# A change to a kernel

A Trainium2 kernel in Tile. Each change is traced through the code before it is run; then its result is given, and at the end why.

## The inputs

From the reference program:

~~~python
D_MODEL = 1024
BATCH = 1
SEQ = 256
DEPTH = 2
GRID_W = 64
CTX_LEN = 256
HEAD_DIM = 64
N_Q_HEADS = 8
N_KV_HEADS = 2
ATTN_WIDTH = N_Q_HEADS * HEAD_DIM
KV_WIDTH = 2 * N_KV_HEADS * HEAD_DIM
CONV_CH = D_MODEL - ATTN_WIDTH
CONF_K = 31
ROPE_AXIS_DIM = HEAD_DIM // 2
ROPE_THETA = 10000.0
Q_BLOCK = 128
EVEN_IN = ATTN_WIDTH + KV_WIDTH + 2 * CONV_CH
SC_K = 3
N_EXPERTS = 16
EC_CAPACITY = 2
EXPERT_FF = 1024
N_MOD = 6
EPS = 1e-6
N_EVEN = (DEPTH + 1) // 2
N_ODD = DEPTH // 2
DEPTH_2 = 1
CHUNK = 64
MEM_LEN = 256
MIX_WIDTH = D_MODEL
FOX_WIDTH = MIX_WIDTH // 2
FOX_HEAD_DIM = 64
FOX_HEADS = FOX_WIDTH // FOX_HEAD_DIM
GLA_WIDTH = MIX_WIDTH - FOX_WIDTH
GLA_HEADS = 4
GLA_VALUE_DIM = GLA_WIDTH // GLA_HEADS
GLA_KEY_DIM = GLA_VALUE_DIM // 2
GLA_KEY_WIDTH = GLA_HEADS * GLA_KEY_DIM
GLA_GATE_RANK = 16
GLA_TAU = 16.0
XATTN_HEADS = 4
XATTN_HEAD_DIM = D_MODEL // XATTN_HEADS
D_FF = 4 * D_MODEL
IN_WIDTH = sum(IN_SIZES)
_drawn_inputs = setup_inputs
def setup_inputs(seed=0):
    out = dict(first_inputs(seed))
    for name, value in second_inputs(seed + 1).items():
        if name != "x":
            out[name + "_2"] = value
    return out
def setup_inputs(seed=0):
    import zlib
    import numpy as np
    out = dict(_drawn_inputs(seed))
    spreads = {}
    factors = {'ev_q_g': 8.0,
     'ev_k_g': 8.0,
     'ev_conv_b': 6.248,
     'ev_ln_b': 8.0,
     'norm_mix_g_2': 3.071,
     'fox_b_f_2': 16.399,
     'fox_q_norm_g_2': 8.0,
     'fox_k_norm_g_2': 8.0,
     'gla_b_gate_2': 8.0,
     'gla_out_norm_g_2': 7.753,
     'norm_xattn_g_2': 8.0,
     'norm_mem_g_2': 8.0,
     'xattn_q_norm_g_2': 8.0,
     'xattn_k_norm_g_2': 8.0,
     'norm_mlp_g_2': 11.577}
    for name, (base, spread) in spreads.items():
        noise = np.random.default_rng([zlib.crc32(name.encode()), seed]).standard_normal(out[name].shape)
        drawn = base * np.exp(spread * noise) if base else spread * noise
        out[name] = jnp.asarray(drawn.astype(out[name].dtype))
    for name, factor in factors.items():
        out[name] = (out[name] * factor).astype(out[name].dtype)
    return out
~~~

## The kernel

This version passes the check below. Parts that the changes do not touch are left out, as marked.

~~~python
import math
from contextlib import ExitStack
import numpy as np
import concourse.bass as bass
import concourse.tile as tile
from concourse import mybir
# ... lines 7 to 12 stand in the diff
PSUM = bass.MemoryType.PSUM
D = 1024
T = 256
KB = 8
NE = 16
CAP = 32
EPS = 1e-6
# ... lines 20 to 53 stand in the diff
    put("U", i[:, None] <= i[None, :])
    put("Uc", (i[:, None] <= i[None, :]) & same)
    put("Us", (i[:, None] > i[None, :]) & same)
    put("ones", 1.0)
    put("inv512", 1.0 / 512)
    put("chunk", (i[:, None] // 64) == np.arange(2)[None, :])
    put("iota", np.arange(1, 33)[None, :])
    put("causal", np.where(i[None, :] > i[:, None], -1e30, 0.0))
    t = np.arange(T)
# ... lines 63 to 73 stand in the diff
    PE, ACT, DVE, POOL = nc.tensor, nc.scalar, nc.vector, nc.gpsimd
    def sbuf(stack, name, **kw):
        return stack.enter_context(tc.tile_pool(name=name, bufs=1, reuse_waits="tile", **kw))
    keep = sbuf(ctx, "keep")
    ring = sbuf(ctx, "ring")
    psum = ctx.enter_context(tc.tile_pool(name="psum", bufs=1, space=PSUM))
    def bank(name="pb"):
        return psum.tile([128, 512], F32, name=name, tag="b", bufs=8)
    def wload(*parts):
        w = ring.tile([128, 4096], F32, name="w", tag="w", bufs=NW)
        for (dst, src) in parts:
            nc.sync.dma_start(dst(w), src)
        return w
    def wcols(src, c0, n):
        return wload((lambda w: w[:, :KB * n].rearrange("p (k c) -> p k c", k=KB),
                      src.rearrange("(k p) c -> p k c", p=128)[:, :, c0:c0 + n]))
# ... lines 90 to 117 stand in the diff
        z = w.shape[1] // n
        (k, v), = dims.items()
        return [w[:, i * z:(i + 1) * z].rearrange("p (k c) -> p k c", k=v) for i in range(n)]
    def mm(o, L, R, start, stop):
        ps = [(a, b) for a in range(len(L)) for b in range(len(R)) if a + b < 2]
        for i, (a, b) in enumerate(ps):
            PE.matmul(o, L[a], R[b], start=start and i == 0, stop=stop and i == len(ps) - 1)
    def sl(X, *idx):
        return [x[(slice(None),) + idx] for x in X]
    def put(X, idx, src, scale):
        if scale is None:
            ACT.activation(X[0][idx], src, AF.Copy)
            DVE.tensor_tensor(X[1][idx], src, X[0][idx].bitcast(F32), op=OP.subtract)
        else:
            ACT.activation(X[0][idx], src, AF.Copy, scale=scale)
            DVE.scalar_tensor_tensor(X[1][idx], src, scale, X[0][idx].bitcast(F32), op0=OP.mult, op1=OP.subtract)
    def operand(X, x, t, gain, ks=range(KB)):
        n = min(4, len(ks) // 2)
        ps = [bank() for i in range(n)]
        for i, k in enumerate(ks):
            PE.transpose(ps[i % n][:, i // n * 128:i // n * 128 + 128], x[:, t, k * 128:k * 128 + 128], ident)
        for i, k in enumerate(ks):
            put(X, (slice(None), k, slice(t * 128, t * 128 + 128)), ps[i % n][:, i // n * 128:i // n * 128 + 128],
# ... lines 141 to 143 left out
    def rstd(pool, ss, n, inv, name="rs", tag=None):
        ms, y, t = (pool.tile([128, n], F32, name=name + x, tag=tag or name + x, bufs=6 if tag else 2) for x in "myt")
        DVE.tensor_scalar(ms, ss, inv, EPS, op0=OP.mult, op1=OP.add)
        ACT.activation(t, ms, AF.Ln)
        ACT.activation(y, t, AF.Exp, scale=-0.5)
        DVE.tensor_tensor(t, y, y, op=OP.mult)
        DVE.scalar_tensor_tensor(t, t, -0.5, ms, op0=OP.mult, op1=OP.mult)
        DVE.scalar_tensor_tensor(y, t, 1.5, y, op0=OP.add, op1=OP.mult)
        return y
    def row_rstd(pool, x, t, scr=None, name="rr"):
        ss = pool.tile([128, 2], F32, name=name + "s", tag=name + "s", bufs=2)
        if scr is not None:
            ACT.activation(scr, x[:, t], AF.Square, accum_out=ss[:, 0:1])
        else:
            for n in range(2):
# ... lines 159 to 166 stand in the diff
    csil = mod.tile([128, KB, 32], F32, name="csil")
    adaT = [mod.tile([128, 48], F32, name=f"adaT{i}") for i in range(2)]
    ctxT = mod.tile([128, 16], F32, name="ctxT")
    m5 = mod.tile([128, 512], F32, name="m5")
    m2 = mod.tile([128, D], F32, name="m2")
    class Ada:
        def __init__(self, l, r):
            self.l, self.r, self.p = l, r, None
            self.w = [wload((lambda w: w[:, :].rearrange("p (k c) -> p k c", k=2),
                             A["ada_w"][l, q * 256:q * 256 + 256, r * 2048:r * 2048 + 2048]
# ... lines 177 to 194 left out
        def cols(self):
# ... lines 196 to 217 left out
        DVE.scalar_tensor_tensor(a, scale, 1.0, g, op0=OP.add, op1=OP.mult)
        return a
    class Pre:
        def __init__(self):
# ... lines 222 to 246 left out
            cv = self.gT = pool.tile([128, 4, T], F32, name="cv")
# ... lines 248 to 253 left out
            POOL.memset(gp[:, :, 271:286], 0.0)
# ... lines 255 to 258 left out
            def turned(src):
                ps = []
                for q in range(0, KB, 2):
                    p = bank()
                    for a in range(2):
                        for t in range(2):
                            PE.transpose(p[:, a * T + t * 128:a * T + t * 128 + 128],
                                         src[:, t, (q + a) * 128:(q + a) * 128 + 128], ident)
                    ps.append(p)
                return ps
            def modulated(dst, ps, g, b):
                for k in range(KB):
                    o = ps[k // 2][:, (k % 2) * T:(k % 2) * T + T]
                    if k % 2:
                        DVE.tensor_scalar(dst[:, k, :], o, g[:, k:k + 1], b[:, k:k + 1], op0=OP.mult, op1=OP.add)
                    else:
                        ACT.activation(dst[:, k, :], o, AF.Identity, bias=b[:, k:k + 1], scale=g[:, k:k + 1])
# ... lines 276 to 282 stand in the diff
                    gcos, gsin = (m5[:, 256 + 128 * i:384 + 128 * i].rearrange("p (t d) -> p t d", t=2) for i in range(2))
                else:
                    gcos, gsin = (pool.tile([128, 2, 64], F32, name=nm + i) for i in "cs")
                for t in range(2):
                    for f in range(2):
                        DVE.tensor_tensor(gcos[:, t, 32 * f:32 * f + 32], cosv[:, t, :], g[:, 32 * f:32 * f + 32],
                                          op=OP.mult)
                    DVE.tensor_tensor(gsin[:, t, 0:32], nsin[:, t, :], g[:, 32:64], op=OP.mult)
                    DVE.tensor_tensor(gsin[:, t, 32:64], sinv[:, t, :], g[:, 0:32], op=OP.mult)
# ... lines 292 to 295 left out
            r00.cols()
            ga = gain(pool, col("n1g", 0, 8), adaT[0][:, 8:16], "ga")
            gc = gain(pool, col("n1g", 0, 8), ctxT[:, 8:16], "gc")
            modulated(hnT, ps, ga, adaT[0])
            def conv(i):
                o = cv[:, i, :]
                for j in range(31):
                    w = col("conv_w", 31 * i + j, 1)
                    if j == 0:
                        DVE.tensor_scalar(o, gp[:, i, 0:T], w, col("conv_b", i, 1), op0=OP.mult, op1=OP.add)
# ... lines 306 to 311 left out
                POOL.tensor_copy(o, col("conv_b", i, 1).to_broadcast([128, T]))
                for j in range(31):
                    POOL.tensor_tensor(x, gp[:, i, j:j + T], col("conv_w", 31 * i + j, 1).to_broadcast([128, T]),
                                       op=OP.mult)
# ... lines 316 to 341 left out
            def heads_ss(src, n, o):
                sq = b2("sq")
# ... lines 344 to 353 left out
            def rope(x, nh, t, nm, o):
                gcos, gsin = rot[nm]
                tmp = b2("tmp")[:, :nh * 64]
                xv, tv, ov = (a.rearrange("p (h d) -> p h d", d=64) for a in (x, tmp, o))
# ... lines 358 to 395 left out
            ps = turned(cx)
# ... lines 397 to 424 left out
            L = {}
            def scores(u):
                t, j = u // 4, u % 4
                ps = [bank() for g in range(2)]
                for g in range(2):
                    PE.matmul(ps[g], qT[64 * g:64 * g + 64, j, t * 128:t * 128 + 128], kT[64 * g:64 * g + 64, :],
                              start=True, stop=True)
                st = pool.tile([128, 4], F32, name="st", tag="st", bufs=4)
                L[u] = []
                for g in range(2):
                    P = b2("P")
                    DVE.tensor_reduce(st[:, g:g + 1], ps[g], axis=AX.X, op=OP.max)
                    DVE.tensor_scalar(st[:, 2 + g:3 + g], st[:, g:g + 1], -0.125, None, op0=OP.mult)
                    ACT.activation(P, ps[g], AF.Exp, bias=st[:, 2 + g:3 + g], scale=0.125,
                                   accum_out=ssum[t][:, 4 * g + j:4 * g + j + 1])
                    L[u].append(P)
            def turn(u):
# ... lines 442 to 447 left out
            def values(u):
                t, j = u // 4, u % 4
                if j == 0:
                    po[t] = bank()
                for g in range(2):
                    o = (4 * g + j) * 64
                    for q in range(4):
                        PE.matmul(po[t][:, o:o + 64], L[u][g][:, q * 128:q * 128 + 128], v[:, q, 64 * g:64 * g + 64],
                                  start=q == 0, stop=q == 3)
            def o_norm(t):
# ... lines 458 to 460 left out
                DVE.tensor_tensor(o.rearrange("p (h d) -> p h d", d=64), fi[:, :, None].to_broadcast([128, 8, 64]),
                                  po[t][:, :].rearrange("p (h d) -> p h d", d=64), op=OP.mult)
                return o
            def o_turn(t, o):
                p = bank()
                for j in range(4):
                    PE.transpose(p[:, j * 128:j * 128 + 128], o[:, j * 128:j * 128 + 128], ident)
                ACT.activation(oT[:, :, t * 128:t * 128 + 128], p[:, :].rearrange("p (j c) -> p j c", j=4), AF.Copy)
# ... lines 469 to 475 stand in the diff
                pv = bank()
# ... lines 477 to 483 stand in the diff
            def ln_act():
                for i in range(4):
                    ACT.activation(cv[:, i, :], cv[:, i, :], AF.Silu, bias=col("ln_b", i, 1), scale=col("ln_g", i, 1))
                exp_ln()
            scores(0)
            r01.mm(3)
            r01.rows()
            scores(1)
            r01.cols()
            r01.m2()
            fills = [lambda q=q: r02.mm(q) for q in range(4)] + [lambda q=q: r10.mm(q) for q in range(4)]
            for u in range(8):
                turn(u)
                if u > 1:
                    fills.pop(0)()
                values(u)
# ... lines 500 to 526 left out
        def add(self, t, n):
# ... lines 528 to 531 left out
    def moe(l, W, fill, between={}):
        with ExitStack() as s:
# ... lines 534 to 543 left out
            pb = bank()
# ... lines 545 to 569 left out
            pr = right.enter_context(tc.tile_pool(name=f"moe{l}r", bufs=1, reuse_waits="tile", side="right"))
# ... lines 571 to 575 left out
            def turn(t, q):
# ... lines 577 to 588 left out
            L = pr.tile([128, 2, NE], F32, name="L")
# ... lines 590 to 617 left out
            st = pr.tile([128, 6], F32, name="mst")
# ... lines 619 to 623 left out
            DVE.tensor_reduce(st[:, 2:4], aff, axis=AX.X, op=OP.add)
            DVE.reciprocal(st[:, 4:6], st[:, 2:4])
            DVE.tensor_tensor(aff, aff, st[:, 4:6, None].to_broadcast([128, 2, NE]), op=OP.mult)
            p = bank()
            for t in range(2):
                PE.transpose(p[0:NE, t * 128:t * 128 + 128], aff[:, t, :], ident)
            filler()
            low(0, slice(0, 512))
            aT = pr.tile([NE, T], F32, name="aT")
            m8 = pr.tile([NE, 8], F32, name="m8")
            src = p[0:NE, :T]
            for i in range(CAP // 8):
# ... lines 636 to 639 left out
            p = bank()
            for t in range(2):
                PE.transpose(p[:, t * NE:t * NE + NE], aT[:, t * 128:t * 128 + 128], ident[0:NE, 0:NE])
            filler()
            low(0, slice(512, 1024))
# ... lines 645 to 653 stand in the diff
            DVE.tensor_tensor(key.rearrange("p t e -> p (t e)"), msk.rearrange("p t e -> p (t e)"),
# ... lines 655 to 661 stand in the diff
                c = slice(256 * half, 256 * half + 256)
                for k in range(KB):
                    p = bank()
                    for i, (x, t) in enumerate(((xh, 0), (xl, 0), (xh, 1), (xl, 1))):
                        PE.matmul(p[:, :256], x[:, t, k * 128:k * 128 + 128], oh[:, t, c], start=i == 0, stop=i == 3)
                    if k % 2 == 0:
                        ACT.activation(xg[:, k, c], p[:, :256], AF.Identity, bias=B2[:, k:k + 1], scale=A2[:, k:k + 1])
                    else:
                        DVE.tensor_scalar(xg[:, k, c], p[:, :256], A2[:, k:k + 1], B2[:, k:k + 1],
                                          op0=OP.mult, op1=OP.add)
            gather(0)
            acc = [[bank(), bank()] for t in range(2)]
            for e in range(NE):
                g4 = [None] * 2
                u4 = [None] * 2
                for q in range(2):
                    g4[q] = wrows(A["moe_w_gate"][l, e], q * 512)
                    u4[q] = wrows(A["moe_w_up"][l, e], q * 512)
                d4 = [wrows(A["moe_w_down"][l, e], q * 512) for q in range(2)]
# ... lines 681 to 731 left out
    class Mem:
# ... lines 733 to 740 left out
        def turn(self):
            g, mx, mT = col("mem_g"), self.mx, self.mT
            for t in range(2):
                for q in range(0, KB, 4):
# ... lines 745 to 747 left out
                    for a in range(4):
# ... lines 749 to 751 left out
                        else:
                            ACT.activation(mT[:, q + a, t * 128:t * 128 + 128], p[:, a * 128:a * 128 + 128], AF.Copy,
                                           scale=g[:, q + a:q + a + 1])
# ... lines 755 to 765 left out
        def chunk(self, c):
# ... lines 767 to 773 left out
        def keys(self):
# ... lines 775 to 777 left out
            sq = mod.tile([128, 256], F32, name="ksq")
# ... lines 779 to 787 left out
            for t in range(2):
                for q in range(0, KB, 4):
# ... lines 790 to 792 left out
                    pv = p[:, :].rearrange("p (a b c) -> p a b c", a=2, b=2)
                    for b in range(2):
                        ACT.activation(M["KT"][:, q + b:q + 4:2, t * 128:t * 128 + 128], pv[:, :, b, :], AF.Copy,
                                       scale=g[:, b:b + 1])
    class Mid:
        def __init__(self):
# ... lines 799 to 858 left out
            def use(i, nm):
                p = ps[nm]
                bias = pool.tile([128, 1], F32, name="bias" + nm, tag="bias" + nm, bufs=2)
# ... lines 862 to 908 left out
        def add(self, t, n):
# ... lines 910 to 939 left out
    def new_pieces(pool, n):
        pieces.clear()
        for i in range(n):
            pieces.append([pool.tile([128, 1024], FR, name=f"w{x}{i}")[:, :] for x in ("h", "l")])
# ... lines 944 to 946 left out
    def post():
        x = h
        top = ExitStack()
        small = sbuf(top, "psmall")
# ... lines 951 to 954 left out
        s6, scr = (ring.tile([128, 4096], F32, name="s", tag="w", bufs=NW) for i in range(2))
        wsm = s6[:, 2048:3072]
        nc.sync.dma_start(wsm, A["w_small"])
        fg = scr[:, 3072:4096]
        nc.sync.dma_start(fg, A["fg"])
        ck = Chunk(X, wi, 512)
        gmix = small.tile([128, KB], F32, name="gmix")
        DVE.tensor_tensor(gmix, col("fin_g"), col("mix_g"), op=OP.mult)
        mx = ExitStack()
        mp = sbuf(mx, "mixp")
        new_pieces(sbuf(mx, "pw"), 4)
        cq.split(0, eng=POOL)
        fv, gv, sr, on = views(scr, 4, k=2)
        hf = [z.rearrange("p t c -> p (t c)") for z in (sr, gv)]
        junk = fv.rearrange("p t c -> p (t c)")
        POOL.tensor_tensor(hf[1], h[:, 1], fg, op=OP.mult)
        s5 = slot()
        slot_pieces()
        xr = s5[:, 0:1024].rearrange("p (t c) -> p t c", t=2)
        fqT, fkT = [s5[:, i * 1024:i * 1024 + 1024].rearrange("p (j c) -> p j c", j=4) for i in (1, 2)]
        qdT, kdT = [s5[:, 3072 + i * 512:3584 + i * 512].rearrange("p (b c) -> p b c", b=2) for i in range(2)]
# ... lines 976 to 983 stand in the diff
        cq.split(1)
        ss = small.tile([128, 2], F32, name="s1")
        s2 = small.tile([128, 2], F32, name="s2")
        ACT.activation(junk, h[:, 0], AF.Square, accum_out=ss[:, 0:1])
        ACT.activation(junk, h[:, 1], AF.Square, accum_out=ss[:, 1:2])
        ACT.activation(junk, hf[1], AF.Square, accum_out=s2[:, 1:2])
        ACT.activation(junk, hf[0], AF.Square, accum_out=s2[:, 0:1])
        r1 = rstd(small, ss, 2, 1.0 / D, "rp1")
        DVE.tensor_tensor(s2, s2, r1, op=OP.mult)
        DVE.tensor_tensor(s2, s2, r1, op=OP.mult)
        r2 = rstd(small, s2, 2, 1.0 / D, "rp2")
        f = small.tile([128, 2, 4], F32, name="f")
# ... lines 996 to 1000 left out
        for e in range(2):
            POOL.memset(Am[e], 0.0)
        ck.split(0, (0,))
        fs = [f[:, t, :] for t in range(2)]
        def fox_use(c, t, name):
            p = c.p[t]
            ss = mp.tile([128, 8], F32, name=name + "ss", tag="fss", bufs=2)
            sq = mp.tile([128, 512], F32, name="foxsq", tag="foxsq", bufs=1)
# ... lines 1009 to 1036 left out
        for k in range(KB):
            mm(pg[:, :T], sl(wsv, slice(k * 128, k * 128 + 128)), sl(X, k), k == 0, k == KB - 1)
        ck.mm(0, 0)
        pf = bank()
        for t in range(2):
            PE.transpose(pf[:, t * 128:t * 128 + 128], fs[t][:, 0:1].to_broadcast([128, 128]), ident)
        fr = mp.tile([128, T], F32, name="fr", tag="fP", bufs=2)
        ACT.activation(fr, pf[:, :T], AF.Copy)
        gT = mp.tile([128, T], F32, name="gatesT", tag="fPT", bufs=2)
# ... lines 1046 to 1048 left out
        fox_T(0, col("fox_qg"), 0.125, fqT)
        ck.mm(1, 0)
        DVE.tensor_scalar(gT[0:8], gT[0:8], col("fox_b")[0:8], None, op0=OP.add)
        log_sigmoid(fr[0:8], gT[0:8], 8, T)
        pgl = [bank() for t in range(2)]
        for t in range(2):
            PE.matmul(pgl[t][:, :256], gT[32:48, t * 128:t * 128 + 128], row("gate2")[32:48, :], start=True, stop=True)
        cg.split(0)
        ck.mm(0, 1)
        fox_T(1, col("fox_qg"), 0.125, fqT)
# ... lines 1059 to 1066 stand in the diff
            log_sigmoid(gl[:, t, :], glx, 128, 256)
            DVE.tensor_scalar(gl[:, t, :], gl[:, t, :], 1.0 / GLA_TAU, None, op0=OP.mult)
# ... lines 1069 to 1079 stand in the diff
        cg.mm(1, 0)
# ... lines 1081 to 1088 stand in the diff
            ACT.activation(e2, pb[:, 0:256], AF.Exp, scale=-1.0)
            es.append((e1, e2))
        cg.mm(0, 1)
        cv.split(0)
        fox_T(0, col("fox_kg"), 1.0, fkT)
        pd = bank()
# ... lines 1095 to 1101 stand in the diff
        fox_T(1, col("fox_kg"), 1.0, fkT)
        cw = Chunk(X, wi, 2056)
        def gla_use(t):
            pq, (e1, e2) = cg.p[t], es[t]
            DVE.scalar_tensor_tensor(qd[:, t, :], pq[:, 0:256], fs[t][:, 2:3], e1[:, 0:256], op0=OP.mult, op1=OP.mult)
            DVE.scalar_tensor_tensor(kd[:, t, :], pq[:, 256:512], fs[t][:, 0:1], e2, op0=OP.mult, op1=OP.mult)
            DVE.scalar_tensor_tensor(k2[:, t, :], pq[:, 256:512], fs[t][:, 0:1], e1[:, 256:512],
                                     op0=OP.mult, op1=OP.mult)
        def gla_T(src, dst):
            p = bank()
            for b in range(2):
                for t in range(2):
                    PE.transpose(p[:, b * T + t * 128:b * T + t * 128 + 128], src[:, t, b * 128:b * 128 + 128], ident)
            ACT.activation(dst.rearrange("p b c -> p (b c)"), p, AF.Copy)
        def scaled(c, dst, t, func=AF.Copy):
            ACT.activation(dst[:, t, :], c.p[t], func, scale=fs[t][:, 0:1])
        gla_use(0)
        cv.mm(0, 0)
        cv.split(1)
        gla_use(1)
        for t in range(2):
            ACT.activation(x[:, t], h[:, t], AF.Copy, scale=fs[t][:, 3:4])
        cv.mm(1, 0)
        gla_T(qd, qdT)
        gla_T(kd, kdT)
        cv.mm(0, 1)
# ... lines 1128 to 1130 left out
        cv.mm(1, 1)
        cr = Chunk(X, wi, 2584)
        mixT = views(slot(FR), 2, k=KB)
        scaled(cv, fv, 0)
        scaled(cv, fv, 1)
        class Fox:
# ... lines 1137 to 1163 stand in the diff
                    PE.transpose(pt[:, q * 128:q * 128 + 128], self.P[:, q * 128:q * 128 + 128], ident)
                self.PT = mp.tile([128, 512], F32, name="fPT", tag="fPT", bufs=2)
                ACT.activation(self.PT, pt, AF.Copy)
            def values(self):
                t, n = self.t, self.n
                for a in range(self.nh):
                    hd = 2 * (self.g + a) + self.e
# ... lines 1171 to 1176 stand in the diff
            DVE.tensor_tensor(xr[:, t, :].rearrange("p (h d) -> p h d", d=64), fi[:, :, None].to_broadcast([128, 8, 64]),
                              po[t][:, :].rearrange("p (h d) -> p h d", d=64), op=OP.mult)
        def fox_mix(t):
            p = bank()
            for j in range(4):
# ... lines 1182 to 1196 stand in the diff
                r0 = 64 * (n % 2)
                for b in range(2):
                    for e in range(2):
                        hd = 2 * b + e
                        PE.matmul(pS[64 * e:64 * e + 64, b * 128:b * 128 + 128],
                                  k2[r0:r0 + 64, n // 2, hd * 64:hd * 64 + 64],
                                  gv[r0:r0 + 64, n // 2, hd * 128:hd * 128 + 128], start=True, stop=True)
                if n == 0:
                    DVE.tensor_copy(S[:, 0].rearrange("p b v -> p (b v)"), pS[:, :256])
                else:
                    for b in range(2):
                        DVE.scalar_tensor_tensor(S[:, n, b, :], S[:, n - 1, b, :], dec[:, b, n:n + 1],
                                                 pS[:, b * 128:b * 128 + 128], op0=OP.mult, op1=OP.add)
        oss = mp.tile([128, 2, 4], F32, name="oss")
        def gla_o(e):
            pz = bank()
            for b in range(2):
                hd = 2 * b + e
                for t in range(2):
                    o = (b * 2 + t) * 128
                    PE.matmul(pz[:, o:o + 128], Am[e][:, b * 2 + t, :], gv[:, t, hd * 128:hd * 128 + 128],
                              start=True, stop=True)
                    for c in range(2):
                        n = 2 * t + c
                        if n:
                            PE.matmul(pz[64 * c:64 * c + 64, o:o + 128],
                                      qdT[64 * e:64 * e + 64, b, n * 64:n * 64 + 64], S[64 * e:64 * e + 64, n - 1, b, :],
                                      start=False, stop=True, skip_group_check=True)
            osq = mp.tile([128, 512], F32, name="osq", tag="foxsq", bufs=1)
            ACT.activation(osq, pz, AF.Square)
            ov = on.rearrange("p t (b e d) -> p t b e d", b=2, e=2)
            DVE.tensor_copy(ov[:, :, :, e, :], pz[:, :].rearrange("p (b t d) -> p t b d", b=2, t=2))
            DVE.tensor_reduce(oss.rearrange("p t (b e) -> p b t e", b=2)[:, :, :, e],
                              osq.rearrange("p (b t d) -> p b t d", b=2, t=2), axis=AX.X, op=OP.add)
        og = col("gla_og")
        def gla_norm():
            r = rstd(mp, oss.rearrange("p t e -> p (t e)"), 8, 1.0 / 128, "ro")
            for t in range(2):
                ov = on[:, t, :].rearrange("p (h d) -> p h d", d=128)
                DVE.tensor_tensor(ov, ov, r[:, 4 * t:4 * t + 4, None].to_broadcast([128, 4, 128]), op=OP.mult)
                POOL.tensor_tensor(on[:, t, :], on[:, t, :], sr[:, t, :], op=OP.mult)
        def gla_mix(t):
            ps = [bank() for i in range(2)]
            for j in range(4):
                PE.transpose(ps[j % 2][:, j // 2 * 128:j // 2 * 128 + 128], on[:, t, j * 128:j * 128 + 128], ident)
            for j in range(4):
                put(mixT, (slice(None), 4 + j, slice(t * 128, t * 128 + 128)),
# ... lines 1244 to 1286 stand in the diff
        exp_ln()
# ... lines 1288 to 1296 stand in the diff
        fox_mix(1)
        gla_mix(0)
        co[1].mm(0, 0)
        co[0].split(1)
        co[0].mm(1, 0)
        gla_mix(1)
        co[1].mm(1, 0)
        def add_x(c, t, n):
            xv = x[:, t, n * 512:n * 512 + 512]
            DVE.tensor_tensor(xv, xv, c.p[t], op=OP.add)
# ... lines 1307 to 1344 left out
        def q_use(n, t):
            p = cq[n].p[t]
            ss = mp.tile([128, 2], F32, name="xss", tag="xss", bufs=2)
            sq = mp.tile([128, 512], F32, name="xsq", tag="foxsq", bufs=1)
# ... lines 1349 to 1357 left out
        def q_T(n, t):
# ... lines 1359 to 1361 left out
            pv = p[:, :].rearrange("p (a b c) -> p a b c", a=2, b=2)
            for b in range(2):
                ACT.activation(qT[:, 4 * n + b:4 * n + 4:2, t * 128:t * 128 + 128], pv[:, :, b, :], AF.Copy,
                               scale=xg2[:, b:b + 1])
        def x_scores(n, t):
            p = bank()
            for a in range(2):
                hd = 2 * n + a
# ... lines 1370 to 1372 left out
            st = mp.tile([128, 8], F32, name="xst", tag="fst", bufs=2)
            P = mp.tile([128, 2, T], F32, name="xP", tag="fP", bufs=2)
            pv = p[:, :].rearrange("p (a c) -> p a c", a=2)
# ... lines 1376 to 1451 left out
        UU = {}
        def up(b):
# ... lines 1454 to 1458 left out
            us = UU[b] = [uu[a][b % 2] for a in range(2)]
# ... lines 1460 to 1491 left out
    def main():
        M["stack"] = ExitStack()
        W = Pre()
        r = W.r11
        moe(0, W, [lambda: r.mm(0), lambda: r.mm(1), lambda: r.mm(2), lambda: r.mm(3), r.rows, r.cols, r.m2])
# ... lines 1497 to 1499 left out
        moe(1, W, [m.turn] + halves,
            {2: lambda: m.chunk(1), 4: m.store, 5: lambda: m.chunk(2), 6: lambda: m.chunk(3), 7: m.keys})
        mods.close()
# ... lines 1503 to 1507 left out
        "w1": "mlp_w1_2", "w2": "mlp_w2_2"}
def layout(inputs):
    I = {k: np.asarray(v) for k, v in inputs.items()}
    g = {k: np.ascontiguousarray(I[v]) for k, v in _BIG.items()}
    for k in ("ev_w_in", "ev_w_out", "sc_w_in", "sc_w_out"):
        g[k] = np.ascontiguousarray(I[k][0])
# ... lines 1514 to 1524 stand in the diff
    put("c_ctx", vec(I["c_ctx"]))
    put("n1g", vec(I["norm1_g"]))
    put("n2g", vec(I["norm2_g"]))
    put("conv_w", I["ev_conv_w"][0].reshape(31, 4, 128).transpose(2, 1, 0).reshape(128, 124))
    put("conv_b", vec(I["ev_conv_b"]))
    put("ln_g", vec(I["ev_ln_g"]))
    put("ln_b", vec(I["ev_ln_b"]))
    put("sc_conv", I["sc_conv_w"][0].reshape(3, 8, 128).transpose(2, 1, 0).reshape(128, 24))
    wr = np.zeros((2, 8, 128, 32), np.float32)
    wr[..., :NE] = I["moe_w_r"].reshape(2, 8, 128, NE)
    put("w_r", wr.transpose(2, 0, 1, 3).reshape(128, 512))
    put("mix_g", vec(I["norm_mix_g_2"]))
    put("fox_qg", np.tile(I["fox_q_norm_g_2"], 2)[:, None])
    put("fox_kg", np.tile(I["fox_k_norm_g_2"], 2)[:, None])
    fb = np.zeros((128, 1), np.float32)
    fb[:8, 0] = I["fox_b_f_2"]
    put("fox_b", fb)
    put("gla_og", vec(I["gla_out_norm_g_2"]))
    put("xat_g", vec(I["norm_xattn_g_2"]))
    put("mem_g", vec(I["norm_mem_g_2"]))
    put("xq_g", vec(I["xattn_q_norm_g_2"]))
# ... lines 1546 to 1552 stand in the diff
        rows[:, o:o + w] = a
    rput("qg", np.broadcast_to(I["ev_q_g"], (128, 64)))
    rput("kg", np.broadcast_to(I["ev_k_g"], (128, 64)))
    g2 = np.zeros((128, 256), np.float32)
    g2[32:48] = I["gla_w_gate2_2"]
    rput("gate2", g2)
    rput("bgate", np.broadcast_to(I["gla_b_gate_2"], (128, 256)))
    g["rows"] = rows
    g["fg"] = np.ascontiguousarray(np.broadcast_to(I["final_g"], (128, D)))
    ab = np.zeros((128, 512), np.float32)
    ab[:24] = I["ada_b"].reshape(24, 512)
    g["adab"] = ab
    sm = np.zeros((KB, 128, 128), np.float32)
    wi = I["w_in_2"].reshape(KB, 128, -1)
# ... lines 1567 to 1573 stand in the diff
    from concourse.bass_utils import run_bass_kernel_spmd as _run
    nc = _bacc.Bacc("TRN2", target_bir_lowering=False, num_devices=1)
    arrays, A = {}, {}
    for name, a in layout(inputs).items():
        arrays[f"in_{name}_dram"] = a
        A[name] = nc.dram_tensor(f"in_{name}_dram", a.shape, mybir.dt.from_np(a.dtype), kind="ExternalInput").ap()
    out = nc.dram_tensor("out_0_dram", (1, T, D), F32, kind="ExternalOutput").ap()
    with tile.TileContext(nc) as tc:
        body(tc, A, out.rearrange("b s d -> (b s) d"))
    r = _run(nc, [arrays], core_ids=[0])
    return r.results[0]["out_0_dram"]
~~~

## The check

Each version is built for the chip and then run in the instruction-level simulator with its race detector on. The run must end, and the outputs must be finite and agree with the reference within bounds. A version can fail by a data race, a semaphore race, a deadlock, NaN or inf, wrong values, a read of memory that it has not written, or a refusal by the build. The simulator fills memory that was never written with NaN and refuses most reads of bytes that still belong to an earlier tile. Tile gives a tile its slot at its first write; tiles of one tag take their slots in the order in which the code first writes them, while other ready work may be reordered; a deadlock over slots is found when the kernel is built.

## Change 1, to the kernel above

~~~diff
--- before.py
+++ after.py
@@ -7,6 +7,7 @@
 from concourse._compat import with_exitstack
 F32 = mybir.dt.float32
 FR = mybir.dt.float32r
+BF16 = mybir.dt.bfloat16
 AF = mybir.ActivationFunctionType
 OP = mybir.AluOpType
 AX = mybir.AxisListType
@@ -20,34 +21,27 @@
 NW = 8
 GLA_TAU = 16.0
 COLS = {}
-_n = 0
-for _name, _w in (
-    ("c", 8), ("c_ctx", 8), ("n1g", 16), ("n2g", 16), ("conv_w", 124), ("conv_b", 4), ("ln_g", 4), ("ln_b", 4),
-    ("sc_conv", 24), ("w_r", 512), ("mix_g", 8), ("fox_qg", 1), ("fox_kg", 1), ("fox_b", 1), ("gla_og", 4),
-    ("xat_g", 8), ("mem_g", 8), ("xq_g", 2), ("xk_g", 2), ("mlp_g", 8),
-    ("fin_g", 8),
+NCOL = []
+for _group in (
+    (("c", 8), ("c_ctx", 8), ("n1g", 16), ("n2g", 16), ("conv_w", 124), ("conv_b", 4), ("ln_g", 4), ("ln_b", 4),
+     ("sc_conv", 24), ("w_r", 512), ("mem_g", 8), ("xk_g", 2), ("inv512", 128), ("iota", 32), ("cos", 64), ("sin", 64),
+     ("nsin", 64)),
+    (("mix_g", 8), ("fox_qg", 1), ("fox_kg", 1), ("fox_b", 1), ("gla_og", 4), ("xat_g", 8), ("xq_g", 2), ("mlp_g", 8),
+     ("fin_g", 8), ("ident", 128), ("U", 128), ("Uc", 128), ("Us", 128), ("ones", 128), ("chunk", 2),
+     ("causal", 128)),
 ):
-    COLS[_name] = (_n, _w)
-    _n += _w
-NCOL = _n
+    _n = 0
+    for _name, _w in _group:
+        COLS[_name] = (len(NCOL), _n, _w)
+        _n += _w
+    NCOL.append(_n)
 ROWS = {}
 _n = 0
 for _name, _w in (("qg", 64), ("kg", 64), ("gate2", 256), ("bgate", 256)):
     ROWS[_name] = (_n, _w)
     _n += _w
 NROW = _n
-CST = {}
-_n = 0
-for _name, _w in (("ident", 128), ("U", 128), ("Uc", 128), ("Us", 128), ("ones", 128), ("inv512", 128),
-                  ("chunk", 2), ("iota", 32), ("causal", 128), ("cos", 64), ("sin", 64), ("nsin", 64)):
-    CST[_name] = (_n, _w)
-    _n += _w
-NCST = _n
-def constants():
-    c = np.zeros((128, NCST), np.float32)
-    def put(name, a):
-        o, w = CST[name]
-        c[:, o:o + w] = a
+def constants(put):
     i = np.arange(128)
     same = (i[:, None] // 64) == (i[None, :] // 64)
     put("ident", np.eye(128))
@@ -63,11 +57,10 @@
     inv = (np.float32(10000.0) ** (-np.arange(0, 32, 2, dtype=np.float32) / np.float32(32))).astype(np.float32)
     ang = np.concatenate([(t // 64).astype(np.float32)[:, None] * inv,
                           (t % 64).astype(np.float32)[:, None] * inv], axis=-1)
+    sin = np.sin(ang).astype(np.float32).reshape(2, 128, 32).transpose(1, 0, 2).reshape(128, 64)
     put("cos", np.cos(ang).astype(np.float32).reshape(2, 128, 32).transpose(1, 0, 2).reshape(128, 64))
-    put("sin", np.sin(ang).astype(np.float32).reshape(2, 128, 32).transpose(1, 0, 2).reshape(128, 64))
-    o, w = CST["sin"]
-    put("nsin", -c[:, o:o + w])
-    return c
+    put("sin", sin)
+    put("nsin", -sin)
 @with_exitstack
 def body(ctx, tc, A, out):
     nc = tc.nc
@@ -90,28 +83,26 @@
     def wrows(src, r0):
         return wload((lambda w: w[:, :].rearrange("p (k c) -> p k c", k=4),
                       src[r0:r0 + 512, :].rearrange("(k p) c -> p k c", p=128)))
-    cols = keep.tile([128, NCOL], F32, name="cols")
-    cst = keep.tile([128, NCST], F32, name="cst")
+    mods = ExitStack()
+    mod = sbuf(mods, "mod")
+    cols = [pool.tile([128, NCOL[i]], F32, name=f"cols{i}") for i, pool in enumerate((mod, keep))]
     rows = keep.tile([128, NROW], F32, name="rows")
     h = keep.tile([128, 2, D], F32, name="h")
-    nc.sync.dma_start(cols, A["cols"])
-    nc.sync.dma_start(cst, A["cst"])
+    for i in range(2):
+        nc.sync.dma_start(cols[i], A[f"cols{i}"])
     nc.sync.dma_start(h, A["x"].rearrange("(t p) d -> p t d", p=128))
     def col(name, a=0, n=None):
-        o, w = COLS[name]
+        i, o, w = COLS[name]
         n = w - a if n is None else n
-        return cols[:, o + a:o + a + n]
+        return cols[i][:, o + a:o + a + n]
     def row(name):
         o, w = ROWS[name]
         return rows[:, o:o + w]
-    def cs(name):
-        o, w = CST[name]
-        return cst[:, o:o + w]
-    ident = cs("ident")
+    ident = col("ident")
     def slot(dt=F32):
         w = ring.tile([128, 4096], dt, name="s", tag="w", bufs=NW)
         turn = keep.tile([1, 8], F32, name="turn", tag="turn", bufs=6)
-        nc.sync.dma_start(turn, A["cst"][0:1, 0:8])
+        nc.sync.dma_start(turn, A["cols0"][0:1, 0:8])
         POOL.tensor_copy(w[0:1, 0:8], turn)
         return w
     def views(w, n, **dims):
@@ -159,8 +150,6 @@
                 ACT.activation(bank(), x[:, t, n * 512:n * 512 + 512], AF.Square, accum_out=ss[:, n:n + 1])
             DVE.tensor_tensor(ss[:, 0:1], ss[:, 0:1], ss[:, 1:2], op=OP.add)
         return rstd(pool, ss[:, 0:1], 1, 1.0 / D, name)
-    mods = ExitStack()
-    mod = sbuf(mods, "mod")
     abr = mod.tile([128, 512], F32, name="abr")
     POOL.dma_start(abr, A["adab"])
     POOL.dma_start(rows, A["rows"])
@@ -276,7 +265,7 @@
             normed(h, xs)
             ps = turned(xs)
             rot = {}
-            cosv, sinv, nsin = (cs(x).rearrange("p (t d) -> p t d", t=2) for x in ("cos", "sin", "nsin"))
+            cosv, sinv, nsin = (col(x).rearrange("p (t d) -> p t d", t=2) for x in ("cos", "sin", "nsin"))
             for nm in ("kg", "qg"):
                 g = row(nm)
                 if nm == "kg":
@@ -469,7 +458,7 @@
             def ln_mean():
                 self.pm = bank()
                 for i in range(4):
-                    PE.matmul(self.pm[:, :T], cs("inv512"), cv[:, i, :], start=i == 0, stop=i == 3)
+                    PE.matmul(self.pm[:, :T], col("inv512"), cv[:, i, :], start=i == 0, stop=i == 3)
                 for i in range(4):
                     DVE.tensor_tensor(cv[:, i, :], cv[:, i, :], self.pm[:, :T], op=OP.subtract)
             def ln_var():
@@ -477,7 +466,7 @@
                 for i in range(4):
                     sq = b2("sqc")[:, :T]
                     ACT.activation(sq, cv[:, i, :], AF.Square)
-                    PE.matmul(pv[:, :T], cs("inv512"), sq, start=i == 0, stop=i == 3)
+                    PE.matmul(pv[:, :T], col("inv512"), sq, start=i == 0, stop=i == 3)
                 r = rstd(pool, pv[:, :T], T, 1.0, "rl", tag="b2")
                 for i in range(4):
                     DVE.tensor_tensor(cv[:, i, :], cv[:, i, :], r, op=OP.mult)
@@ -645,9 +634,9 @@
             msk = pr.tile([128, 2, NE], F32, name="msk")
             DVE.tensor_copy(msk.rearrange("p t e -> p (t e)"), p[:, 0:2 * NE])
             p = bank()
-            PE.matmul(p[:, 0:NE], cs("U"), msk[:, 0, :], start=True, stop=True)
-            PE.matmul(p[:, NE:2 * NE], cs("ones"), msk[:, 0, :], start=True, stop=False)
-            PE.matmul(p[:, NE:2 * NE], cs("U"), msk[:, 1, :], start=False, stop=True)
+            PE.matmul(p[:, 0:NE], col("U"), msk[:, 0, :], start=True, stop=True)
+            PE.matmul(p[:, NE:2 * NE], col("ones"), msk[:, 0, :], start=True, stop=False)
+            PE.matmul(p[:, NE:2 * NE], col("U"), msk[:, 1, :], start=False, stop=True)
             filler(9)
             low(1, slice(0, 512))
             key = pr.tile([128, 2, NE], F32, name="key")
@@ -655,7 +644,7 @@
                               p[:, 0:2 * NE], op=OP.mult)
             for t in range(2):
                 ov = oh[:, t, :].rearrange("p (e s) -> p e s", e=NE)
-                DVE.tensor_tensor(ov, cs("iota")[:, None, :].to_broadcast([128, NE, CAP]),
+                DVE.tensor_tensor(ov, col("iota")[:, None, :].to_broadcast([128, NE, CAP]),
                                   key[:, t, :, None].to_broadcast([128, NE, CAP]), op=OP.is_equal)
             low(1, slice(512, 1024))
             def gather(half):
@@ -976,8 +965,16 @@
         qd, kd, k2, gl = [s6[:, i * 512:i * 512 + 512].rearrange("p (t c) -> p t c", t=2) for i in range(4)]
         Am = [s6[:, 2048 + i * 512:2560 + i * 512].rearrange("p (a c) -> p a c", a=4) for i in range(2)]
         S = s6[:, 3072:3840].rearrange("p (n b v) -> p n b v", n=3, b=2)
-        ncT = s6[:, 3840:4096]
-        POOL.memset(ncT, 0.0)
+        lfr = small.tile([128, 2, 40], F32, name="lfr")
+        cF = small.tile([40, T], FR, name="cF")
+        sel = small.tile([40, 8], FR, name="sel")
+        identb = small.tile([128, 128], BF16, name="identb")
+        mask = small.tile([128, T], BF16, name="mask")
+        DVE.tensor_tensor(sel, ident[0:40, 0:8], ident[0:40, 32:40], op=OP.add)
+        DVE.tensor_copy(identb, ident)
+        DVE.tensor_copy(mask[:, 128:256], col("causal"))
+        POOL.memset(mask[:, 0:128], 0.0)
+        POOL.memset(lfr, 0.0)
         for t in range(2):
             operand(X, h, t, gmix)
         DVE.tensor_tensor(hf[0], h[:, 0], fg, op=OP.mult)
@@ -1059,8 +1056,8 @@
         p = bank()
         for t in range(2):
             PE.transpose(p[:, t * 8:t * 8 + 8], fr[0:8, t * 128:t * 128 + 128], ident[0:8, 0:8])
-        lfr = mp.tile([128, 2, 8], F32, name="lfr")
-        DVE.tensor_copy(lfr.rearrange("p t e -> p (t e)"), p[:, 0:16])
+        for o in (0, 32):
+            DVE.tensor_copy(lfr[:, :, o:o + 8], p[:, 0:16].rearrange("p (t e) -> p t e", t=2))
         for t in range(2):
             glx = mp.tile([128, 256], F32, name="glx", tag="fP", bufs=2)
             DVE.tensor_tensor(glx, row("bgate"), pgl[t][:, :256], op=OP.add)
@@ -1069,11 +1066,13 @@
         ck.mm(1, 1)
         cv = Chunk(X, wi, 1024)
         p = bank()
-        PE.matmul(p[0:8, 0:128], lfr[:, 0, :], cs("U"), start=True, stop=True)
-        PE.matmul(p[0:8, 128:256], lfr[:, 0, :], cs("ones"), start=True, stop=False)
-        PE.matmul(p[0:8, 128:256], lfr[:, 1, :], cs("U"), start=False, stop=True)
+        PE.matmul(p[0:40, 0:128], lfr[:, 0, :], col("U"), start=True, stop=True)
+        PE.matmul(p[0:40, 128:256], lfr[:, 0, :], col("ones"), start=True, stop=False)
+        PE.matmul(p[0:40, 128:256], lfr[:, 1, :], col("U"), start=False, stop=True)
         fox_use(ck, 0, "k")
-        DVE.tensor_scalar(ncT[0:8, :], p[0:8, :T], -1.0, None, op0=OP.mult)
+        ACT.activation(cF, p[0:40, :T], AF.Copy, scale=-1.0)
+        DVE.scalar_tensor_tensor(cF[32:40, :], p[32:40, :T], -1.0, cF[32:40, :].bitcast(F32),
+                                 op0=OP.mult, op1=OP.subtract)
         cg.mm(0, 0)
         cg.split(1)
         fox_use(ck, 1, "k")
@@ -1081,8 +1080,8 @@
         es = []
         for t in range(2):
             pb = bank()
-            PE.matmul(pb[:, 0:256], cs("Uc"), gl[:, t, :], start=True, stop=True)
-            PE.matmul(pb[:, 256:512], cs("Us"), gl[:, t, :], start=True, stop=True)
+            PE.matmul(pb[:, 0:256], col("Uc"), gl[:, t, :], start=True, stop=True)
+            PE.matmul(pb[:, 256:512], col("Us"), gl[:, t, :], start=True, stop=True)
             e1 = mp.tile([128, 512], F32, name="e1", tag="fPT", bufs=2)
             e2 = mp.tile([128, 256], F32, name="e2", tag="fP", bufs=2)
             ACT.activation(e1, pb, AF.Exp)
@@ -1095,7 +1094,7 @@
         for t in range(2):
             for b in range(2):
                 o = (b * 2 + t) * 2
-                PE.matmul(pd[:, o:o + 2], gl[:, t, b * 128:b * 128 + 128], cs("chunk"), start=True, stop=True)
+                PE.matmul(pd[:, o:o + 2], gl[:, t, b * 128:b * 128 + 128], col("chunk"), start=True, stop=True)
         dec = mp.tile([128, 2, 4], F32, name="dec")
         ACT.activation(dec.rearrange("p b n -> p (b n)"), pd[:, 0:8], AF.Exp)
         cg.mm(1, 1)
@@ -1137,27 +1136,17 @@
             def __init__(self, t, g, e):
                 self.t, self.g, self.e = t, g, e
                 self.n, self.nh = 128 * (t + 1), 4 // (t + 1)
-            def scores(self):
-                t, e, n = self.t, self.e, self.n
-                self.ps = bank()
-                for a in range(self.nh):
-                    j = self.g + a
-                    o = self.ps[:, a * n:a * n + n]
-                    PE.matmul(o, fqT[64 * e:64 * e + 64, j, t * 128:t * 128 + 128],
-                              fkT[64 * e:64 * e + 64, j, 0:n], start=True, stop=False)
-                    PE.matmul(o, ident[:, 2 * j + e:2 * j + e + 1].to_broadcast([128, 128]), ncT[:, 0:n],
-                              start=False, stop=False)
-                    PE.matmul(o[:, n - 128:n], ident, cs("causal"), start=False, stop=True)
+            def max_exp(self, P):
+                t, n = self.t, self.n
                 st = mp.tile([128, 8], F32, name="fst", tag="fst", bufs=2)
-                self.P = mp.tile([128, 512], F32, name="fP", tag="fP", bufs=2)
+                self.P = P
                 pv = self.ps[:, :].rearrange("p (a c) -> p a c", a=self.nh)
                 DVE.tensor_reduce(st[:, 0:self.nh], pv, axis=AX.X, op=OP.max)
                 DVE.tensor_scalar(st[:, 4:4 + self.nh], st[:, 0:self.nh], -1.0, None, op0=OP.mult)
                 for a in range(self.nh):
-                    hd = 2 * (self.g + a) + e
-                    ACT.activation(self.P[:, a * n:a * n + n], pv[:, a, :], AF.Exp, bias=st[:, 4 + a:5 + a],
+                    hd = 2 * (self.g + a) + self.e
+                    ACT.activation(P[:, a * n:a * n + n], pv[:, a, :], AF.Exp, bias=st[:, 4 + a:5 + a],
                                    accum_out=ssum[t][:, hd:hd + 1])
-                return self
             def trans(self):
                 pt = bank()
                 for q in range(4):
@@ -1171,6 +1160,25 @@
                     for q in range(t + 1):
                         PE.matmul(po[t][:, hd * 64:hd * 64 + 64], self.PT[:, a * n + q * 128:a * n + q * 128 + 128],
                                   fv[:, q, hd * 64:hd * 64 + 64], start=q == 0, stop=q == t)
+        def fox_scores(us, Ps):
+            t, g, n, nh = us[0].t, us[0].g, us[0].n, us[0].nh
+            for u in us:
+                u.ps = bank()
+                PE.matmul(u.ps, identb, mask[:, None, T - n:T].to_broadcast([128, nh, n]), start=True, stop=False)
+            for a in range(nh):
+                for u in us:
+                    hd = 2 * (g + a) + u.e
+                    PE.matmul(u.ps[:, a * n:a * n + n], sel[:, hd:hd + 1].to_broadcast([40, 128]), cF[:, 0:n],
+                              start=False, stop=False)
+            for a in range(nh):
+                for u in us:
+                    r = slice(64 * u.e, 64 * u.e + 64)
+                    PE.matmul(u.ps[:, a * n:a * n + n], fqT[r, g + a, t * 128:t * 128 + 128], fkT[r, g + a, 0:n],
+                              start=False, stop=a == nh - 1)
+            for u, P in zip(us, Ps):
+                u.max_exp(P)
+        def fox_P():
+            return mp.tile([128, 512], F32, name="fP", tag="fP", bufs=2)
         def fox_out(t):
             fi = mp.tile([128, 8], F32, name="finv", tag="finv", bufs=2)
             DVE.reciprocal(fi, ssum[t])
@@ -1182,15 +1190,18 @@
                 PE.transpose(p[:, j * 128:j * 128 + 128], xr[:, t, j * 128:j * 128 + 128], ident)
             put(mixT, (slice(None), slice(0, 4), slice(t * 128, t * 128 + 128)),
                 p[:, :].rearrange("p (j c) -> p j c", j=4), None)
-        def gla_A(e):
-            pa = bank()
+        def gla_A():
+            pa = [bank() for e in range(2)]
             for b in range(2):
                 for t in range(2):
                     o = (b * 2 + t) * 128
-                    PE.matmul(pa[:, o:o + 128], kdT[64 * e:64 * e + 64, b, t * 128:t * 128 + 128],
-                              qdT[64 * e:64 * e + 64, b, t * 128:t * 128 + 128], start=True, stop=True)
-            DVE.copy_predicated(Am[e], cs("Uc").bitcast(mybir.dt.uint32)[:, None, :].to_broadcast([128, 4, 128]),
-                                pa[:, :].rearrange("p (a c) -> p a c", a=4))
+                    for e in range(2):
+                        r = slice(64 * e, 64 * e + 64)
+                        PE.matmul(pa[e][:, o:o + 128], kdT[r, b, t * 128:t * 128 + 128],
+                                  qdT[r, b, t * 128:t * 128 + 128], start=True, stop=True)
+            for e in range(2):
+                DVE.copy_predicated(Am[e], col("Uc").bitcast(mybir.dt.uint32)[:, None, :].to_broadcast([128, 4, 128]),
+                                    pa[e][:, :].rearrange("p (a c) -> p a c", a=4))
         def gla_S():
             for n in range(3):
                 pS = bank()
@@ -1244,43 +1255,40 @@
                     ps[j % 2][:, j // 2 * 128:j // 2 * 128 + 128], og[:, j:j + 1])
         ssum = [mp.tile([128, 8], F32, name=f"fsum{t}") for t in range(2)]
         U = [Fox(0, 0, 0), Fox(0, 0, 1), Fox(1, 0, 0), Fox(1, 0, 1), Fox(1, 2, 0), Fox(1, 2, 1)]
-        U[0].scores()
+        fox_scores(U[0:2], [fox_P(), fox_P()])
         po = [bank(), None]
         cw.mm(0, 0)
         cw.split(1)
-        U[1].scores()
         cw.mm(1, 0)
         U[0].trans()
+        U[1].trans()
         cw.mm(0, 1)
         cr.split(0)
+        fox_scores(U[2:4], [z.rearrange("p t c -> p (t c)") for z in (qd, kd)])
         U[0].values()
-        U[1].trans()
-        U[2].scores()
+        U[1].values()
         cw.mm(1, 1)
         scaled(cw, gv, 0)
         scaled(cw, gv, 1)
-        U[1].values()
         fox_out(0)
-        gla_A(0)
+        gla_A()
         cr.mm(0, 0)
         cr.split(1)
         U[2].trans()
-        U[3].scores()
+        U[3].trans()
         co = [Chunk(mixT, A["w_out"], 0)]
         cr.mm(1, 0)
+        fox_scores(U[4:6], [fox_P(), fox_P()])
         po[1] = bank()
         U[2].values()
-        gla_A(1)
+        U[3].values()
         gla_S()
-        U[3].trans()
-        U[4].scores()
         cr.mm(0, 1)
         co[0].split(0)
-        U[3].values()
         gla_o(0)
         fox_mix(0)
         U[4].trans()
-        U[5].scores()
+        U[5].trans()
         cr.mm(1, 1)
         scaled(cr, sr, 0, AF.Silu)
         scaled(cr, sr, 1, AF.Silu)
@@ -1288,9 +1296,8 @@
         gla_o(1)
         co.append(Chunk(mixT, A["w_out"], 512))
         U[4].values()
+        U[5].values()
         gla_norm()
-        U[5].trans()
-        U[5].values()
         fox_out(1)
         co[0].mm(0, 0)
         co[1].split(0)
@@ -1514,11 +1521,10 @@
     g["x"] = np.ascontiguousarray(I["x"][0])
     g["ctx"] = np.ascontiguousarray(I["ctx"][0])
     g["mem"] = np.ascontiguousarray(I["mem_2"][0])
-    cols = np.zeros((128, NCOL), np.float32)
+    cols = [np.zeros((128, n), np.float32) for n in NCOL]
     def put(name, a):
-        o, w = COLS[name]
-        assert a.shape == (128, w), (name, a.shape)
-        cols[:, o:o + w] = a
+        i, o, w = COLS[name]
+        cols[i][:, o:o + w] = a
     def vec(a):
         return a.reshape(-1, 128).T
     put("c", vec(I["c"]))
@@ -1546,7 +1552,8 @@
     put("xk_g", vec(I["xattn_k_norm_g_2"]))
     put("mlp_g", vec(I["norm_mlp_g_2"]))
     put("fin_g", vec(I["final_g"]))
-    g["cols"] = cols
+    constants(put)
+    g["cols0"], g["cols1"] = cols
     rows = np.zeros((128, NROW), np.float32)
     def rput(name, a):
         o, w = ROWS[name]
@@ -1567,7 +1574,6 @@
     sm[..., 0:8] = wi[..., 1536:1544]
     sm[..., 32:48] = wi[..., 2568:2584]
     g["w_small"] = np.ascontiguousarray(sm.transpose(1, 0, 2).reshape(128, 1024))
-    g["cst"] = constants()
     return g
 def kernel(**inputs):
     import concourse.bacc as _bacc
~~~

### Trace

1. Hunks in order.
- `BF16` added.
- `COLS` split into group 0 (`cols0`) and group 1 (`cols1`); `CST` merged in; `nsin` built from a local `sin`.
- `mod` opens earlier; `cols[0]` lies in `mod`, `cols[1]` in `keep`; `slot` reads `cols0`.
- `cs(...)` becomes `col(...)` in rope, layer norm, MoE, GLA.
- `ncT` removed; `lfr [128,2,40]`, `cF [40,256]` FR, `sel [40,8]` FR, `identb`, `mask` bf16 added in `small`.
- `lfr` copied to columns 0:8 and 32:40; prefix matmuls write `p[0:40]`; `cF` written by ACT then DVE.
- `Fox.scores` replaced by `fox_scores` (two banks of tag `b` per call) and `max_exp`; tags `fst`, `fP`.
- `gla_A` takes two banks at once.
- Schedule reordered in pairs; U2 and U3 use `qd`, `kd` as P.
- Host layout emits `cols0`, `cols1`.

2. Lifetime of `cols0`. `mods.close()` comes after `moe(1, ...)`. Does `post` read group 0? The printed names in `post` are `fin_g`, `mix_g`, `fox_b`, `fox_qg`, `fox_kg`, `gla_og`, `ident`, `U`, `Uc`, `Us`, `ones`, `chunk`, `causal`, all in group 1. `mem_g` is read in `Mem.turn`, and `iota` in `moe`, before the close. The reads of `xk_g`, `xq_g`, `xat_g` and `mlp_g` are left out. `slot` reads the DRAM tensor `A["cols0"]`, not the tile. No printed read outlives its pool.

3. Space. Old `keep`: 771 + 1122 = 1893 columns. New: group 1 is 41 + 768 + 2 = 811, group 0 is 1082, sum 1893. Before `post` the total is unchanged. In `post`, 1082 × 4 = 4328 B are freed; `small` gains 320 + 1024 + 32 + 256 + 512 = 2144 B. The net is a decrease.

4. New constants. `sel = ident[0:40,0:8] + ident[0:40,32:40]`: column j holds 1 at rows j and 32+j; both inputs start at partition 0. `mask[:,0:128]` is zeroed by POOL, `mask[:,128:256]` gets `causal`; −1e30 is inside bf16's range. `lfr` is zeroed whole before columns 0:8 and 32:40 are copied in, so columns 8:32 read as 0 and not NaN.

5. `cF`. The three matmuls write `p[0:40,0:128]` and `p[0:40,128:256]`; the second `start=True` clears bits only, the third accumulates onto 128:256. ACT writes −p rounded to FR on all 40 rows. DVE then sets rows 32:40 to (−p) − hi = lo; its PSUM and SBUF inputs both start at partition 32, and only one is PSUM. Its read of `cF` orders it after ACT, so the two never share bank `p`. `sel[:,hd]` picks hi (row hd) plus lo (row 32+hd); rows 8:32 are 0 × 0. The bias equals the old `ncT` row.

6. Accumulation in `fox_scores`. t=0: n=128, nh=4, mask slice 128:256 repeated four times, 512 columns. t=1: n=256, nh=2, slice 0:256 (zeros, then causal) twice, 512 columns. One `start=True` covers the whole bank on 128 partitions; every later matmul has `start=False` and adds. Masked entries stay near −1e30 and exp gives 0; the diagonal is unmasked, so each max is finite. Heads: hd = 2(g+a)+e gives 0..7 for U0/U1, 0..3 for U2/U3, 4..7 for U4/U5. Values hold. Whether the builder takes a stride-0 FR stationary operand of 40 rows, or a bf16 matmul in this group, the Trainium skill does not say.

7. Array rows per bank. PE order for `fox_scores(U[0:2])`, banks A (e=0) and B (e=1):
- mask→A, mask→B: `identb`, 128 rows, full array.
- `sel` matmuls, a=0..3: A, B, A, B, A, B, A, B, with operands `sel`/`cF` on partitions 0:40, row position 0.
- score matmuls: a=0 →A from `fqT[0:64]`, a=0 →B from `fqT[64:128]`, then a=1 likewise, up to a=3.

Bank A is written from row position 0 in both stages. Bank B is written by `sel` from rows 0..39 and by the scores from rows 64..127: disjoint row groups, both writing all 128 partitions of the same bank. Can they be in flight together? The Trainium skill, "TensorE: Matmul & The Clock Gate", states that the row position follows the operands' start partition, that matmuls on distinct row groups run concurrently, and that matmuls start and end in program order; that is an order of starts and of ends, not a promise that one has drained before another begins. The Trainium skill, "PSUM — Partial Sum Buffer", states that different row tiles may not access one bank at the same time and that software must synchronise them.

8. What separates them? The last `sel` write (→B, columns 384:512) is followed by one matmul (rows 0:64 →A), then the rows-64 matmul →B, columns 0:128. Different columns of one bank × quadrant still collide. Tile gives two TensorE instructions queue order only; one bank per `u` separates the two score streams from each other but not `sel` from the e=1 scores. The rows-64 matmul waits on `fqT`, `fkT`, written long before by DVE; no wait on the `sel` matmuls exists. The single matmul between is no completion signal. The removed code used `ident[:, ...]` broadcast and a zero-padded 128-row `ncT`, so only one partial row tile ever wrote a bank; that padding went away with `POOL.memset(ncT, 0.0)`. The same pattern recurs for U3 (last `sel` →256:512, then scores →0:256) and U5. Bank B has an unordered write pair from two row tiles.

9. `gla_A`. `pa[0]` takes rows 0:64 only and `pa[1]` rows 64:128 only; each matmul is a single start/stop group on its own 128 columns. Separate banks close this one.

10. `qd`, `kd` as P. Each is 512 columns of `s6`. Last reads are `gla_T(qd, qdT)` and `gla_T(kd, kdT)`, earlier in the code; `gla_S` reads `k2`, `gla_A` reads `qdT`/`kdT`. The exp writes cover 0:256 and 256:512 before `trans` reads them, and Tile tracks the write after read.

11. Slots. `fP` (2): U0, U1 take both after `e2` is consumed in `gla_use`; freed by their `trans`, ahead of U4, U5. `fPT` (2): U0/U1 freed by `values` before U2/U3 `trans`, and those before U4/U5. `fst` (2): one per u in a pair. Banks: the long-held ones are two for the current chunk and one `po`; with two score banks or two `pa` and one or two short-lived ones the count stays under 8. `Chunk` itself is left out. No cycle forms on the printed lines.

12. Weighing. Values, initialisation, space and slots close. A build refusal of the FR or bf16 operands rests on builder behaviour not printed. The standing fault is step 8: the rows-0 `sel` matmuls and the rows-64 score matmuls share `U[1].ps` with no semaphore, present on every schedule from the first `fox_scores` call. The remaining doubt is whether the intervening rows-0 matmul counts as ordering. The forecast is a PSUM bank conflict reported as a data race.

Verdict before the run: it fails with a data race (chance of passing: 37 in 100).

### Result

The version failed with a data race.

~~~text
PsumBankConflict: PSUM bank conflict (core 0): PE WRITE(pb_6618) and the earlier PE WRITE(pb_6618) both use PSUM bank 0, partitions 0-31, and nothing orders them: the earlier instruction is PE instruction #3749 and engine PE is only synchronized with PE instructions through #3681. PSUM collision: two Tensor Engine matmuls from different row tiles (stationary operands at SBUF partitions 0 and 64, tiling mode 64x128) write the same PSUM bank quadrant (partitions 0-127 and 0-127) without ordering. The PE array runs different row tiles of one tiling mode concurrently; on trn2 this is NRT error 1004 (PSUM_COLLISION) at 4 or more fp32 columns per matmul and silently wrong sums at 1-2 columns.
Prior Instruction I-6627 :  PE Matmult out=[dt.float32@pb_6618_set+384:[[512, 128], [1, 128]]] in=[dt.float32r@cF_6061_set:[[256, 40], [1, 128]], dt.float32r@sel_6062_set+7:[[8, 40], [0, 128]]] start_tensor_calc=False stop_tensor_calc=False tile_size=(64, 128) tile_position=(0, 0) 
Current Instruction I-6629 :  PE Matmult out=[dt.float32@pb_6618_set:[[512, 128], [1, 128]]] in=[dt.float32@s_6052_set+264192:[[4096, 64], [1, 128]], dt.float32@s_6052_set+263168:[[4096, 64], [1, 128]]] start_tensor_calc=False stop_tensor_calc=False tile_size=(64, 128) tile_position=(64, 0) 
~~~

## Trying a fix

Steps 7 and 8 found it: I-6627, a `sel`/`cF` matmul at position (0, 0), and I-6629, a score matmul at (64, 0), both in 64x128 mode, write `pb_6618`. Padding both operands to 128 rows restores the full-array matmul; `U[3]` and `U[5]` share the line.

~~~diff
--- before.py
+++ after.py
@@ -966,10 +966,10 @@
         Am = [s6[:, 2048 + i * 512:2560 + i * 512].rearrange("p (a c) -> p a c", a=4) for i in range(2)]
         S = s6[:, 3072:3840].rearrange("p (n b v) -> p n b v", n=3, b=2)
-        lfr = small.tile([128, 2, 40], F32, name="lfr")
-        cF = small.tile([40, T], FR, name="cF")
-        sel = small.tile([40, 8], FR, name="sel")
+        lfr = small.tile([128, 2, 128], F32, name="lfr")
+        cF = small.tile([128, T], FR, name="cF")
+        sel = small.tile([128, 8], FR, name="sel")
         identb = small.tile([128, 128], BF16, name="identb")
         mask = small.tile([128, T], BF16, name="mask")
-        DVE.tensor_tensor(sel, ident[0:40, 0:8], ident[0:40, 32:40], op=OP.add)
+        DVE.tensor_tensor(sel, ident[:, 0:8], ident[:, 32:40], op=OP.add)
         DVE.tensor_copy(identb, ident)
         DVE.tensor_copy(mask[:, 128:256], col("causal"))
@@ -1067,9 +1067,9 @@
         cv = Chunk(X, wi, 1024)
         p = bank()
-        PE.matmul(p[0:40, 0:128], lfr[:, 0, :], col("U"), start=True, stop=True)
-        PE.matmul(p[0:40, 128:256], lfr[:, 0, :], col("ones"), start=True, stop=False)
-        PE.matmul(p[0:40, 128:256], lfr[:, 1, :], col("U"), start=False, stop=True)
+        PE.matmul(p[:, 0:128], lfr[:, 0, :], col("U"), start=True, stop=True)
+        PE.matmul(p[:, 128:256], lfr[:, 0, :], col("ones"), start=True, stop=False)
+        PE.matmul(p[:, 128:256], lfr[:, 1, :], col("U"), start=False, stop=True)
         fox_use(ck, 0, "k")
-        ACT.activation(cF, p[0:40, :T], AF.Copy, scale=-1.0)
+        ACT.activation(cF, p[:, :T], AF.Copy, scale=-1.0)
         DVE.scalar_tensor_tensor(cF[32:40, :], p[32:40, :T], -1.0, cF[32:40, :].bitcast(F32),
                                  op0=OP.mult, op1=OP.subtract)
@@ -1169,5 +1169,5 @@
                 for u in us:
                     hd = 2 * (g + a) + u.e
-                    PE.matmul(u.ps[:, a * n:a * n + n], sel[:, hd:hd + 1].to_broadcast([40, 128]), cF[:, 0:n],
+                    PE.matmul(u.ps[:, a * n:a * n + n], sel[:, hd:hd + 1].to_broadcast([128, 128]), cF[:, 0:n],
                               start=False, stop=False)
             for a in range(nh):
~~~

The `sel` matmuls now span the full array, so each score bank sees only one partial row tile, as in the passing kernel. Rows 40 to 127 of `lfr`'s product and of `sel` are zero, so values stay. `lfr` grows by 704 bytes per partition, inside the 2184 that step 3 leaves. The first stop may hide a later fault in the reordered schedule or in values, though the printed lines show none. Chance of passing: 87 in 100.

The patched version passed the check.

The pass confirms that zero-padded 128-row operands remove the conflict in the simulator; the patched version was not run on a chip. It cures the fault: the bias matmuls now span the full array, so no two partial row tiles write one score bank. It gives up the 40-row bias contraction and its possible overlap with matmuls on the other row tile; the paired schedule stays. No printed line shows another place to mend. Widening the prefix matmuls was not tested alone.

## Why change 1 failed

The rule that decides the case stands in the Trainium skill, "PSUM — Partial Sum Buffer": different row tiles may not write one PSUM bank at the same time, and software must order them. Before the change, the 128-row `ident[:, ...]` broadcast and the zeroed `ncT` made each bias matmul span the full array.

The hazard is also one of the chip: at 128 columns that page gives error 1004 when the writes overlap (not run).

The trace in hindsight. The forecast was right, and steps 7 and 8 decided it.

The message settles step 12's doubt: the matmul in between gives no ordering. Step 6's build doubts close too, since the failing version was built with the 40-row stride-0 FR operand and the bf16 mask matmul. The patched version keeps the lines of steps 2 and 9 to 11, and its pass bears out their conclusions in the simulator.

Step 2 rested partly on left-out reads, step 11 on the left-out `Chunk`, and step 8's "written long before by DVE" on the left-out body of `fox_T`.

To carry over. When a change shortens a matmul's contraction to 64 partitions or fewer, list the start partition of every partial-row matmul that writes the same PSUM bank. Two different row positions in one tiling mode on one bank × quadrant call for a cure, such as a wait or an explicit drain, separate banks, or zero padding of one operand pair to 128 rows.
